# A change to a kernel

A Trainium2 kernel in raw Bass. Each change is traced through the code before it is run; then its result is given, and at the end why.

## The inputs

From the reference program:

~~~python
D_MODEL = 1024
BATCH = 1
SEQ = 512
DEPTH = 2
NSA_HEADS = 8
NSA_KV_HEADS = 2
NSA_GROUP = NSA_HEADS // NSA_KV_HEADS
HEAD_DIM = 64
ROPE_DIMS = HEAD_DIM // 4
ROPE_THETA = 500000.0
CMP_BLOCK = 32
CMP_STRIDE = 16
CMP_HIDDEN = 2 * HEAD_DIM
SLC_BLOCK = 64
SLC_TOPK = 16
WINDOW = 512
Q_BLOCK = 128
SLC_Q_CHUNK = 32
NSA_WIDTH = NSA_HEADS * HEAD_DIM
KV_WIDTH = NSA_KV_HEADS * HEAD_DIM
S5_WIDTH = 256
S5_GROUP_CH = 16
S5_GROUPS = S5_WIDTH // S5_GROUP_CH
S5_STATE = 64
N_BRANCHES = 2
N_EXPERT_GROUPS = 4
EXPERTS_PER_GROUP = 8
N_EXPERTS = N_EXPERT_GROUPS * EXPERTS_PER_GROUP
EXPERT_TOP_K = 2
EXPERT_FF = 512
MOE_BLOCK = 128
RMS_EPS = 1e-6
NEG_BIG = -1e30
IN_COLS = NSA_WIDTH + 6 * KV_WIDTH + 3 * NSA_HEADS + S5_WIDTH + N_BRANCHES * D_MODEL
kernel_name = 'hybrid_nsa_s5_hiermoe_trunk'
~~~

The reference program's inputs, by name, type and shape:

~~~text
x: float32 [1, 512, 1024]
positions: int32 [1, 512]
norm_mix: float32 [2, 1024]
norm_ffn: float32 [2, 1024]
w_in: float32 [2, 1024, 3608]
q_gain: float32 [2, 64]
k_gain: float32 [2, 64]
cmp_k_pos: float32 [2, 32, 64]
cmp_k_w1: float32 [2, 2048, 128]
cmp_k_w2: float32 [2, 128, 64]
cmp_v_pos: float32 [2, 32, 64]
cmp_v_w1: float32 [2, 2048, 128]
cmp_v_w2: float32 [2, 128, 64]
s5_a_re: float32 [2, 16, 64]
s5_a_im: float32 [2, 16, 64]
s5_log_dt: float32 [2, 16]
s5_b_re: float32 [2, 16, 64, 16]
s5_b_im: float32 [2, 16, 64, 16]
s5_c_re: float32 [2, 16, 16, 64]
s5_c_im: float32 [2, 16, 16, 64]
s5_d: float32 [2, 256]
s5_glu: float32 [2, 256, 512]
proj_nsa: float32 [2, 512, 1024]
proj_s5: float32 [2, 256, 1024]
w_out: float32 [2, 1024, 1024]
router_group: float32 [2, 1024, 4]
router_group_bias: float32 [2, 4]
router_expert: float32 [2, 1024, 32]
router_expert_bias: float32 [2, 32]
expert_gate: float32 [2, 32, 1024, 512]
expert_up: float32 [2, 32, 1024, 512]
expert_down: float32 [2, 32, 512, 1024]
~~~

## The kernel

This version passes the check below. Parts that the changes do not touch are left out, as marked.

~~~python
from contextlib import ExitStack
import numpy as np
import concourse.bass as bass
from concourse import mybir
F32 = mybir.dt.float32
I32 = mybir.dt.int32
ALU = mybir.AluOpType
ACT = mybir.ActivationFunctionType
AX = mybir.AxisListType
P = 128
D = 1024
S = 512
NT = S // P
KD = D // P
DEPTH = 2
HEADS = 8
KVH = 2
GRP = HEADS // KVH
DH = 64
HALF = 8
NCMP = 31
CSTR = 16
CBLK = 32
NST = 8
SCH = 16
NE = 32
FF = 512
KF = FF // P
CAP = 64
PAIRS = NE // 2
NR = 4 + NE
EPS = 1e-6
BIG = 1e30
SCALE = DH ** -0.5
C_Q, C_KC, C_KS, C_G, C_U, C_GA, C_GS = 0, 512, 768, 1280, 1304, 1560, 2584
CW = 256
TWO_PI = 2 * np.pi
# ... lines 38 to 40 left out
PI_MAX = 3.1415925
ROUND = 12582912.0
CHUNKS = ([("w_in", C_U, KD, CW), ("w_in", C_KC, KD, CW), ("w_in", C_Q, KD, CW), ("w_in", C_Q + CW, KD, CW),
# ... lines 44 to 47 left out
NRING = 3
SEQ = [("u", 0), ("u", 1), ("s5t", 0), ("bu", 0), ("kc", 0), ("vc", 0), ("bu", 1), ("hid", 0), ("hid", 1)]
# ... lines 50 to 57 left out
GROUPS = [s for s in SEQ if s[0] not in ("s5t", "bu", "y")]
GIDX = {g: i for i, g in enumerate(GROUPS)}
NBANK = 4
CMPB, SLC, WIN = range(3)
UNITS = [(qt, j, br) for qt in range(NT) for j in range(KVH) for br in range(3)]
def key_tiles(unit):
    qt, j, br = unit
    return 1 if br == CMPB else qt + 1
def first_tr(n):
    return sum(key_tiles(u) for u in UNITS[:n])
def trunk(nc, a, out):
    with ExitStack() as ctx:
        def sb(name, shape, dt=F32):
            return ctx.enter_context(nc.sbuf_tensor(name, shape, dt))
        sems = []
        def sem(name, layer=True):
            s = ctx.enter_context(nc.semaphore(name))
            if layer:
                sems.append(s)
            return s
# ... lines 78 to 83 left out
        KB = 256
        arena = sb("arena", [P, 130 * KB])
        def view(at_kb, *shape):
            n = int(np.prod(shape))
            v = arena[:, int(at_kb * KB):int(at_kb * KB) + n]
            names = "abcd"[:len(shape)]
            if len(shape) == 1:
                return v
            return v.rearrange(f"p ({' '.join(names)}) -> p {' '.join(names)}", **dict(zip(names, shape)))
        gate_w = [gate_a[:, :, :], view(0, KD, FF)]
        up_w = [view(16, KD, FF), view(32, KD, FF)]
        down_w = [view(48, KF, D), view(64, KF, D)]
        xrow = view(80, D)
        xg = view(88, KD, 2 * CAP)
        hid = view(97, FF)
        actT = [view(84, KF, CAP), view(85, KF, CAP)]
        silu = view(86, FF)
        yslot = view(92, D)
        ytok = [view(4 * i, D) for i in range(2 * NT)]
        ring = [view(8 * i, KD * CW) for i in range(NRING)]
        gates = view(24, 16, S)
        qn = view(56, 2, 12 * DH)
# ... lines 106 to 119 left out
        PAD = 256
# ... lines 121 to 137 left out
        ident = sb("ident", [P, P])
        causal = sb("causal", [P, P])
        before = sb("before", [P, P])
# ... lines 141 to 156 left out
        g_ffn = sb("g_ffn", [P, KD])
# ... lines 158 to 160 left out
        w_r = sb("w_r", [P, KD, NR])
# ... lines 162 to 168 left out
        stat = sb("stat", [P, 3, 4])
# ... lines 170 to 175 left out
        rscale = sb("rscale", [P, 2, GRP])
        rs = sb("rs", [P, 12, NT])
        place = sb("place", [P, 8, NT, 2])
        wnow = sb("wnow", [P, NT, 2])
        row_y = sb("row_y", [P, NT, 2], I32)
        row_tab = sb("row_tab", [P, NT, 2], I32)
        table = view(96, P).bitcast(I32)
        slot_tok = view(96.5, 1).bitcast(I32)
        MAXR = S // CAP
        h_rows = nc.dram_tensor("h_rows", (S, D), F32, kind="Internal").ap()
        y_rows = nc.dram_tensor("y_rows", (PAIRS * P, D), F32, kind="Internal").ap()
        tab_rows = nc.dram_tensor("tab_rows", (P * MAXR * PAIRS, 1), I32, kind="Internal").ap()
        cnt = sb("cnt", [P, 10])
        rounds = sb("rounds", [P, 1], I32)
        bank = ctx.enter_context(nc.psum_tensor("bank", [P, 8, 512], F32))
        x_in = sem("x_in", False)
# ... lines 192 to 201 left out
        gain_in = sem("gain_in")
        mix_in = sem("mix_in")
        norm = {}
# ... lines 205 to 242 left out
        r_member = sem("r_member")
        prefix_mm = sem("prefix_mm")
        rounds_ready = sem("rounds_ready")
        gate_in = [sem(f"gate_in{i}") for i in range(2)]
        up_in = [sem(f"up_in{i}") for i in range(2)]
        down_in = [sem(f"down_in{i}") for i in range(2)]
        gate_free = [sem(f"gate_free{i}") for i in range(2)]
        up_free = [sem(f"up_free{i}") for i in range(2)]
        down_free = [sem(f"down_free{i}") for i in range(2)]
        table_zero = sem("table_zero")
        table_out = sem("table_out")
        place_ready = sem("place_ready")
        table_put = sem("table_put")
        table_in = sem("table_in")
        h_out = sem("h_out")
        slot_copied = sem("slot_copied")
        rows_in = sem("rows_in")
        xt_done = sem("xt_done")
        xg_ready = sem("xg_ready")
        silu_done = sem("silu_done")
        act_ready = sem("act_ready")
        at_done = sem("at_done")
        at_ready = sem("at_ready")
        y_ready = sem("y_ready")
# ... lines 267 to 273 left out
        N_POOL = 13
        N_DVE_CONST = 9
        def last_use(c):
            if c < 6:
                return pj_done, GIDX[[("u", 1), ("vc", 0)][c] if c < 2 else ("tok", c, NT - 1)] + 1
            if c < 14:
                return pj_done, GIDX[("gate", 2 * (c - 6) + 1)] + 1
            if c < 17:
                return merge_mm, KD // 2 if c == 15 else KD
            return out_mm, NT * (c - 16)
        class Chain:
            def __init__(self, eng, s):
                self.eng, self.s, self.n = eng, s, 0
            def __call__(self, ins):
                ins.then_inc(self.s, 1)
                self.n += 1
                return self.n
            def sync(self, n=None):
                self.eng.wait_ge(self.s, self.n if n is None else n)
            def do(self, ins):
                self(ins)
                self.sync()
        def wait_reg(eng, s, value):
            eng.wait_ge(s, value)
            eng.sem_inc(tick, 1)
        def close_layer(eng, l):
            eng.drain().then_inc(arrived, 1)
            wait_reg(eng, cleared, l + 1)
        def lay(name, l):
            ap = a[name]
            if len(ap.shape) == 2:
                return ap[bass.ds(l, 1), :].rearrange("o n -> (o n)")
            if len(ap.shape) == 3:
                return ap[bass.ds(l, 1), :, :].rearrange("o m n -> (o m) n")
            return ap[bass.ds(l, 1), :, :, :].rearrange("o g m n -> (o g) m n")
        block = ctx.enter_context(nc.Block())
        @block.gpsimd
        def _(pool):
            n = [0]
            def step(ins):
                ins.then_inc(pool_const, 1)
                n[0] += 1
# ... lines 316 to 333 left out
            step(pool.memset(qstat[:, :, :], 1.0))
            assert n[0] == N_POOL
            with pool.Fori(0, DEPTH) as l:
                pool.wait_ge(x_mixed, 4 * NT)
                pool.memset(table, 0).then_inc(table_zero, 1)
                pool.wait_ge(table_zero, 1)
                pool.dma_start(tab_rows.rearrange("(p n) o -> p (n o)", p=P), table).then_inc(table_out, 16)
                pool.wait_ge(table_out, 16)
                pool.wait_ge(place_ready, 2)
                for t in range(NT):
                    for k in range(2):
                        pool.indirect_dma_start(tab_rows[:, :], bass.IndirectOffsetOnAxis(ap=row_tab[:, t, k:k + 1], axis=0),
                                                tok_i[:, t:t + 1], None).then_inc(table_put, 16)
                pool.wait_ge(table_put, 16 * 2 * NT)
                pool.dma_start(table, tab_rows.rearrange("(p n) o -> p (n o)", p=P)).then_inc(table_in, 16)
                pool.wait_ge(table_in, 16)
                pool.wait_ge(h_out, 16)
                pool.wait_ge(rounds_ready, 1)
                nb = pool.value_load(rounds[0:1, 0:1], min_val=1, max_val=MAXR)
                with pool.Fori(0, nb) as b:
                    with pool.Fori(0, PAIRS) as p:
                        it = b * PAIRS + p
                        wait_reg(pool, xg_ready, it * 2 + 1)
                        pool.tensor_copy(slot_tok, table[:, bass.ds(it, 1)]).then_inc(slot_copied, 1)
                        wait_reg(pool, slot_copied, it + 1)
                        pool.indirect_dma_start(xrow, None, h_rows[:, :],
                                                bass.IndirectOffsetOnAxis(ap=slot_tok, axis=0)).then_inc(rows_in, 16)
                    wait_reg(pool, y_out, b * (PAIRS * 16) + (PAIRS * 16 + 16))
                    for k in range(2):
                        for t in range(NT):
                            pool.indirect_dma_start(ytok[2 * t + k], None, y_rows[:, :],
                                                    bass.IndirectOffsetOnAxis(ap=row_y[:, t, k:k + 1], axis=0))\
                                .then_inc(y_tok[2 * t + k], 16)
                    wait_reg(pool, combined, b + 2)
                pool.dma_reset()
                wait_reg(pool, arrived, (l + 1) * 4)
                for s in sems:
                    pool.sem_clear(s)
                pool.sem_inc(cleared, 1)
        @block.sync
        def _(sp):
# ... lines 375 to 381 left out
            with sp.Fori(0, DEPTH) as l:
                def small(s, dst, src):
                    sp.dma_start(dst, src, allow_slow_non_contiguous=True).then_inc(s, 16)
                def weights(c):
                    name, col, k, n = CHUNKS[c]
                    if c >= NRING:
                        sp.wait_ge(*last_use(c - NRING))
                    dst = ring[c % NRING].rearrange("p (k n) -> p k n", k=k)
                    if name == "proj_nsa":
                        src = lay(name, l)[:, col:col + n].rearrange("(j g d) n -> j d g n", j=KVH, g=GRP)
                        for j in range(KVH):
                            for g in range(GRP):
                                sp.dma_start(dst[DH * j:DH * j + DH, g, :], src[j, :, g, :]).then_inc(ring_in[c % NRING], 16)
                    else:
                        src = lay(name, l)[:, col:col + n].rearrange("(k p) n -> p k n", p=P)
                        sp.dma_start(dst, src).then_inc(ring_in[c % NRING], 16)
                small(gain_in, g_mix[:, :], lay("norm_mix", l).rearrange("(k p) -> p k", p=P))
                small(gain_in, g_ffn[:, :], lay("norm_ffn", l).rearrange("(k p) -> p k", p=P))
                weights(0)
                for i, name in enumerate(("s5_a_re", "s5_a_im")):
                    small(s5_in, sa[:, i, :], lay(name, l).rearrange("(t g) n -> (g n) t", g=2))
                dts = lay("s5_log_dt", l).rearrange("(t g) -> g t", g=2)
                for g in range(2):
                    small(s5_in, sa[DH * g:DH * g + DH, 2, :], dts[g:g + 1, :].broadcast_to([DH, NST]))
                for i, name in enumerate(("s5_b_re", "s5_b_im")):
                    small(s5_in, sbm[:, i, :, :], lay(name, l).rearrange("(t g) n c -> (g n) t c", g=2))
# ... lines 408 to 416 left out
                for i, c in enumerate("kv"):
                    for m in range(0, CSTR, 8):
                        small(mix_in, w1[:, i, m:m + 8, :],
                              lay(f"cmp_{c}_w1", l).rearrange("(m p) n -> p m n", p=P)[:, m:m + 8, :])
                    small(mix_in, cpos[:, i, :], lay(f"cmp_{c}_pos", l).rearrange("(m e) d -> (e d) m", e=2))
                    small(mix_in, w2[:, i, :], lay(f"cmp_{c}_w2", l))
                small(mix_in, w_ng[:, :, :], lay("w_in", l)[:, C_G:C_G + 24].rearrange("(k p) n -> p k n", p=P))
                small(mix_in, q_gain[:, :], lay("q_gain", l).partition_broadcast(P))
                small(mix_in, k_gain[:, :], lay("k_gain", l).partition_broadcast(P))
                small(mix_in, w_r[:, :, 0:4], lay("router_group", l).rearrange("(k p) n -> p k n", p=P))
                small(mix_in, w_r[:, :, 4:NR], lay("router_expert", l).rearrange("(k p) n -> p k n", p=P))
                small(mix_in, b_r[:, 0:4], lay("router_group_bias", l).partition_broadcast(P))
                small(mix_in, b_r[:, 4:NR], lay("router_expert_bias", l).partition_broadcast(P))
                small(mix_in, w_glu, lay("s5_glu", l).rearrange("(k p) n -> p k n", p=P))
                for c in range(2, len(CHUNKS)):
                    weights(c)
                sp.wait_ge(norm["ffn", "h"], NT)
                sp.dma_start(h_rows.rearrange("(t p) d -> p t d", p=P), h[:, :, :]).then_inc(h_out, 16)
                def load_pair(p, it):
                    for names in (("gate", "up"), ("down",)):
                        for e, n in [(e, n) for e in range(2) for n in names]:
                            row = (l * NE + p * 2 + e)
                            dst, free, landed = {"gate": (gate_w[e], gate_free[e], gate_in[e]),
                                                 "up": (up_w[e], up_free[e], up_in[e]),
                                                 "down": (down_w[e], down_free[e], down_in[e])}[n]
                            src = a["expert_" + n][bass.ds(row, 1), :, :].rearrange("o (k p) n -> p (o k) n", p=P)
                            if it is not None:
                                wait_reg(sp, free, it)
                            sp.dma_start(dst, src).then_inc(landed, 16)
                sp.wait_ge(x_mixed, 4 * NT)
                load_pair(0, None)
                sp.wait_ge(rounds_ready, 1)
                nb = sp.value_load(rounds[0:1, 0:1], min_val=1, max_val=S // CAP)
                with sp.Fori(1, nb * PAIRS) as it:
                    wait_reg(sp, combined, it // PAIRS + 1)
                    load_pair(it % PAIRS, it)
                close_layer(sp, l)
# ... lines 454 to 456 left out
        N_MIX_IN = 16 * (8 + 1 + 2 + 2 + 2 + 1)
        def ring_count(c):
            return sum(16 * HEADS if CHUNKS[i][0] == "proj_nsa" else 16 for i in range(c % NRING, c + 1, NRING))
        @block.tensor
        def _(pe):
            def chunk(c):
                pe.wait_ge(ring_in[c % NRING], ring_count(c))
                return ring[c % NRING].rearrange("p (k n) -> p k n", k=CHUNKS[c][2])
            def turn(which):
                for t in range(NT):
                    pe.wait_ge(norm[which, "h"], t + 1)
                    for q in range(2):
                        i = 2 * t + q
                        if i >= 4:
                            pe.wait_ge(norm[which, "hT"], i - 3)
                        for k in range(4):
                            m = pe.transpose(bank[:, i % 4, P * k:P * k + P],
                                             h[:, t, P * (4 * q + k):P * (4 * q + k) + P], ident[:, :])
                        m.then_inc(norm[which, "tr"], 1)
            def mm(dst, pairs):
                for i, (w, m) in enumerate(pairs):
                    r = pe.matmul(dst, w, m, start=(i == 0), stop=(i == len(pairs) - 1))
                return r
            def group(g):
# ... lines 481 to 503 left out
                elif kind == "hid":
                    pe.wait_ge(mix_in, N_MIX_IN)
                    pe.wait_ge(pj_evac, GIDX[("vc" if g[1] else "kc", 0)] + 1)
                    for hh in range(KVH):
# ... lines 508 to 512 left out
                elif kind == "cmp":
                    pe.wait_ge(pj_evac, GIDX[("hid", g[1])] + 1)
                    for hh in range(KVH):
                        r = mm(b[0:NCMP, DH * hh:DH * hh + DH],
# ... lines 517 to 587 left out
                def turn_tile(kt):
                    c = c0 + kt
                    if c >= 2:
                        pe.wait_ge(evac_act if c % 2 == 0 else evac_dve, c // 2)
                    for g in range(GRP):
                        if kt == 0:
                            pe.wait_ge(p_ready, GRP * n + g + 1)
                        r = pe.transpose(bank[0:w, 4 + c % 2, P * g:P * g + P],
                                         prob[:, n % 2, g, P * kt:P * kt + w], ident[:, :])
                    r.then_inc(tr_done, 1)
                def add_tile(kt):
                    c = c0 + kt
                    pe.wait_ge(evac_act if c % 2 == 0 else evac_dve, c // 2 + 1)
                    v = (vcs[0:NCMP, DH * j:DH * j + DH] if br == CMPB else
                         raw[:, kt, 640 + 256 * (br - 1) + DH * j:640 + 256 * (br - 1) + DH * j + DH])
                    r = pe.matmul(bank[DH * j:DH * j + DH, 6 + u % 2, :], v, pT[0:w, c % 4, :],
                                  start=(br == CMPB), stop=(br == WIN and kt == nt - 1))
                    r.then_inc(pv_done, 1)
# ... lines 606 to 612 left out
            def merge():
                ws = chunk(14)
                for m in range(KD):
                    wa = chunk(15 + m // 4)
                    o = P * (m % 4)
                    if m >= 2:
                        pe.wait_ge(merged, m - 1)
                    mm(bank[:, 2 * (m % 2), :], [(wa[:, k, o:o + P], oT[:, k, :]) for k in range(4)])
                    r = mm(bank[:, 2 * (m % 2) + 1, :], [(ws[:, k, P * m:P * m + P], sT[:, k, :]) for k in range(2)])
                    r.then_inc(merge_mm, 1)
            def project_out():
                pe.wait_ge(merged, KD)
                for j in range(4):
                    w = chunk(17 + j)
                    for t in range(NT):
                        i = NT * j + t
                        if i >= 4:
                            pe.wait_ge(x_mixed, i - 3)
                        r = mm(bank[:, 4 + i % 4, 0:CW],
                               [(mergedT[:, k, P * t:P * t + P], w[:, k, :]) for k in range(KD)])
                        r.then_inc(out_mm, 1)
            def route():
                pe.wait_ge(norm["ffn", "hT"], 8)
                pe.wait_ge(mix_in, N_MIX_IN)
                for t in range(NT):
                    r = mm(bank[:, 4, NR * t:NR * t + NR],
# ... lines 639 to 641 left out
                for t in range(NT):
                    mm(bank[:, 5, NE * t:NE * t + NE],
                       [(ones[:, :], member[:, i, :]) for i in range(t)] + [(before[:, :], member[:, t, :])])
                r = mm(bank[:, 5, NE * NT:NE * NT + NE], [(ones[:, :], member[:, i, :]) for i in range(NT)])
                r.then_inc(prefix_mm, 1)
            def experts():
                pe.wait_ge(rounds_ready, 1)
                nb = pe.value_load(rounds[0:1, 0:1], min_val=1, max_val=S // CAP)
                with pe.Fori(0, nb) as b:
                    with pe.Fori(0, PAIRS) as p:
                        it = b * PAIRS + p
                        wait_reg(pe, rows_in, it * 16 + 16)
                        for k in range(KD):
                            r = pe.transpose(bank[:, k // 4, P * (k % 4):P * (k % 4) + P],
                                             xrow[:, P * k:P * k + P], ident[:, :])
                            if k % 4 == 3:
                                r.then_inc(xt_done, 1)
                        wait_reg(pe, xg_ready, it * 2 + 3)
                        def into(e, w, landed, free, o):
                            wait_reg(pe, landed, it * 16 + 16)
                            mm(bank[CAP * e:CAP * e + CAP, 2 + o, :],
                               [(xg[:, k, CAP * e:CAP * e + CAP], w[:, k, :]) for k in range(KD)]).then_inc(free, 1)
                        def turn_act(e):
                            wait_reg(pe, act_ready, it * 2 + (e + 1))
                            rows = slice(CAP * e, CAP * e + CAP)
                            for f in range(KF):
                                r = pe.transpose(bank[:, 6 + e, CAP * f:CAP * f + CAP], hid[rows, P * f:P * f + P],
                                                 ident[rows, rows])
                            r.then_inc(at_done, 1)
                        def down(e):
                            wait_reg(pe, at_ready, it * 2 + (e + 1))
                            wait_reg(pe, down_in[e], it * 16 + 16)
                            for half in range(2):
                                r = mm(bank[CAP * e:CAP * e + CAP, 4 + half, :],
                                       [(actT[e][:, f, :], down_w[e][:, f, 512 * half:512 * half + 512])
                                        for f in range(KF)])
                            r.then_inc(down_free[e], 1)
                        into(0, gate_w[0], gate_in[0], gate_free[0], 0)
                        into(0, up_w[0], up_in[0], up_free[0], 1)
                        into(1, gate_w[1], gate_in[1], gate_free[1], 0)
                        turn_act(0)
                        into(1, up_w[1], up_in[1], up_free[1], 1)
                        wait_reg(pe, y_ready, it + 1)
                        down(0)
                        turn_act(1)
                        down(1)
            pe.wait_ge(pool_const, N_POOL)
            pe.wait_ge(dve_const, N_DVE_CONST)
            with pe.Fori(0, DEPTH) as l:
                turn("mix")
                pe.wait_ge(norm["mix", "hT"], 8)
                for g in SEQ:
                    if g[0] in ("s5t", "bu", "y"):
# ... lines 695 to 712 left out
        def _(act):
            def sums(which):
                for t in range(NT):
                    if which == "ffn":
                        act.wait_ge(x_mixed, 3 * NT + t + 1)
                    if t:
                        act.wait_ge(norm[which, "sums"], t)
                    act.activation(junk, x[:, t, :], ACT.Square, accum_out=stat[:, 0, t:t + 1])\
                       .then_inc(norm[which, "sums"], 1)
                act.wait_ge(norm[which, "mean"], 1)
                act.activation(stat[:, 2, :], stat[:, 1, :], ACT.Sqrt).then_inc(norm[which, "root"], 1)
            def evac(g):
                i = GIDX[g]
# ... lines 726 to 742 left out
                elif kind == "hid":
                    act.activation(hb[:, g[1]:g[1] + 1], b[:, 2 * NCMP:2 * NCMP + 1], ACT.Copy).then_inc(act_chain, 1)
                    act.wait_ge(act_chain, g[1] + 1)
                    r = act.activation(gcmp[:, g[1], 0:2 * NCMP], b[:, 0:2 * NCMP], ACT.Gelu_apprx_tanh,
# ... lines 747 to 762 left out
            def exps(n):
                qt, j, br = UNITS[n]
                nk = NCMP if br == CMPB else P * (qt + 1)
                if n == 0:
                    act.wait_ge(sT_ready, 2)
                if n >= 2:
                    act.wait_ge(tr_done, first_tr(n - 1))
                for g in range(GRP):
                    act.wait_ge(max_ready, GRP * n + g + 1)
                    act.activation(prob[:, n % 2, g, 0:nk], bank[:, g, 0:nk], ACT.Exp, scale=SCALE,
                                   bias=nbias[:, n % 2, g:g + 1], accum_out=rsum[:, n % 2, g:g + 1])\
                       .then_inc(exp_done, 1)
            def evac_probs(n):
                qt, j, br = UNITS[n]
                w = NCMP if br == CMPB else P
                for kt in range(key_tiles(UNITS[n])):
# ... lines 779 to 782 left out
                    if c >= 4:
                        act.wait_ge(pv_done, c - 3)
                    act.activation(pT[0:w, c % 4, :], bank[0:w, 4, :], ACT.Copy).then_inc(evac_act, 1)
                if br == WIN:
                    act.wait_ge(pv_done, first_tr(n + 1))
# ... lines 788 to 795 left out
            with act.Fori(0, DEPTH) as l:
# ... lines 797 to 803 left out
                act.activation(s5v[:, 6, :], s5v[:, 3, :], ACT.Sin).then_inc(s5_trig, 1)
                act.wait_ge(norm["mix", "tr"], 8)
                for g in GROUPS:
                    if g == ("z", 0):
# ... lines 808 to 827 left out
                nb = act.value_load(rounds[0:1, 0:1], min_val=1, max_val=S // CAP)
                act.sem_inc(y_ready, 1)
                act.sem_inc(y_out, 16)
                with act.Fori(0, nb) as b:
                    wait_reg(act, combined, b + 1)
                    with act.Fori(0, PAIRS) as p:
                        it = b * PAIRS + p
                        for e in range(2):
                            wait_reg(act, up_free[e], it + 1)
                            rows = slice(CAP * e, CAP * e + CAP)
                            act.activation(silu[rows, :], bank[rows, 2, :], ACT.Silu).then_inc(silu_done, 1)
                            wait_reg(act, at_done, it * 2 + (e + 1))
                            act.activation(actT[e].rearrange("p a b -> p (a b)"), bank[:, 6 + e, 0:KF * CAP],
                                           ACT.Copy).then_inc(at_ready, 1)
                        wait_reg(act, down_free[1], it + 1)
                        wait_reg(act, y_out, it * 16 + 16)
                        act.activation(yslot[:, 0:512], bank[:, 4, :], ACT.Copy)
                        act.activation(yslot[:, 512:1024], bank[:, 5, :], ACT.Copy).then_inc(y_ready, 1)
                        dst = y_rows.rearrange("(i p) d -> i p d", p=P)[bass.ds(p, 1), :, :].rearrange("o p d -> (o p) d")
                        wait_reg(act, y_ready, it + 2)
                        act.dma_start(dst, yslot).then_inc(y_out, 16)
                close_layer(act, l)
        @block.vector
        def _(dve):
            TT, TS, STT = dve.tensor_tensor, dve.tensor_scalar, dve.scalar_tensor_tensor
            def bc(ap, n):
                shape = list(ap.shape)
                return ap.unsqueeze(len(shape)).broadcast_to(shape + [n])
            def mid(ap, n):
                p, m = ap.shape
                return ap.unsqueeze(1).broadcast_to([p, n, m])
            def reduce_angle(link, src, k, sin_in, cos_in, last):
                link.do(TS(k, src, 1.0 / TWO_PI, ROUND, ALU.mult, ALU.add))
                link.do(TS(k, k, ROUND, None, ALU.subtract))
                link.do(STT(sin_in, k, -PI_1, src, ALU.mult, ALU.add))
                link.do(STT(sin_in, k, -PI_2, sin_in, ALU.mult, ALU.add))
                link.do(STT(sin_in, k, -PI_3, sin_in, ALU.mult, ALU.add))
                link.do(TS(cos_in, sin_in, np.pi / 2, None, ALU.add))
                link.do(TS(k, cos_in, float(np.pi), TWO_PI, ALU.is_gt, ALU.mult))
                link.do(TT(cos_in, cos_in, k, ALU.subtract))
                TS(cos_in, cos_in, PI_MAX, -PI_MAX, ALU.min, ALU.max).then_inc(last, 1)
                TS(sin_in, sin_in, PI_MAX, -PI_MAX, ALU.min, ALU.max).then_inc(last, 1)
            for tile in (scm[:, :, :, :], bbw[:, :, :, :], scanbuf):
                dve.memset(tile, 0.0).then_inc(dve_const, 1)
# ... lines 872 to 895 left out
            with dve.Fori(0, DEPTH) as l:
                link = Chain(dve, dve_chain)
                do = link.do
                def normalise(which, gain):
                    dve.wait_ge(norm[which, "sums"], NT)
                    TS(stat[:, 1, :], stat[:, 0, :], 1.0 / D, EPS, ALU.mult, ALU.add).then_inc(norm[which, "mean"], 1)
                    dve.wait_ge(norm[which, "root"], 1)
                    do(dve.reciprocal(stat[:, 0, :], stat[:, 2, :]))
                    for t in range(NT):
                        TS(h[:, t, :], x[:, t, :], stat[:, 0, t:t + 1], None, ALU.mult).then_inc(norm[which, "h"], 1)
                    dve.wait_ge(gain_in, 32)
                    for i in range(2 * NT):
                        t, q = i // 2, i % 2
                        dve.wait_ge(norm[which, "tr"], i + 1)
                        TT(hT[:, 4 * q:4 * q + 4, P * t:P * t + P], bank[:, i % 4, :].rearrange("p (k t) -> p k t", k=4),
                           bc(gain[:, 4 * q:4 * q + 4], P), ALU.mult).then_inc(norm[which, "hT"], 1)
                normalise("mix", g_mix)
                v = lambda i: s5v[:, i, :]
# ... lines 914 to 957 left out
                def scan(T):
                    A = [scanbuf[:, 0, :], scanbuf[:, 1, :]]
                    B = [scanbuf[:, 2, :], scanbuf[:, 3, :]]
# ... lines 961 to 996 left out
                def sums_qk():
                    dve.wait_ge(pj_evac, GIDX[("ng", 0)] + 1)
                    for t in range(NT):
                        do(TT(sq[:, :], raw[:, t, :], raw[:, t, :], ALU.mult))
                        do(dve.tensor_reduce(qstat[:, 0, 16 * t:16 * t + 16],
                                             sq[:, :].rearrange("p (n d) -> p n d", d=DH), AX.X, ALU.add))
                    do(TT(sq[0:NCMP, 0:P], kcraw[0:NCMP, :], kcraw[0:NCMP, :], ALU.mult))
                    do(dve.tensor_reduce(qstat[0:NCMP, 0, 64:66],
                                         sq[0:NCMP, 0:P].rearrange("p (n d) -> p n d", d=DH), AX.X, ALU.add))
                    TS(qstat[:, 1, :], qstat[:, 0, :], 1.0 / DH, EPS, ALU.mult, ALU.add).then_inc(qk_mean, 1)
                def rope(X, n, rows, col):
                    x1, x2 = X[:, :, 0:HALF], X[:, :, HALF:2 * HALF]
                    c, s = mid(cost[rows, col, :], n), mid(sint[rows, col, :], n)
                    for i, (u, w) in enumerate(((x1, c), (x2, s), (x2, c), (x1, s))):
                        link(TT(rtmp[rows, i, 0:n, :], u, w, ALU.mult))
                    link.sync()
                    r1 = TT(x1, rtmp[rows, 0, 0:n, :], rtmp[rows, 1, 0:n, :], ALU.subtract)
                    r2 = TT(x2, rtmp[rows, 2, 0:n, :], rtmp[rows, 3, 0:n, :], ALU.add)
                    return r1, r2
                def norm_qk(t):
# ... lines 1017 to 1019 left out
                    Q = qn[:, t % 2, 0:512]
                    K = qn[:, t % 2, 512:768]
# ... lines 1022 to 1046 left out
                do(dve.reciprocal(qstat[:, 0, :], qstat[:, 2, :]))
                dve.wait_ge(mix_in, N_MIX_IN)
                for t in range(NT):
                    norm_qk(t)
# ... lines 1051 to 1059 left out
                def maxima(n):
                    qt, j, br = UNITS[n]
                    nk = NCMP if br == CMPB else P * (qt + 1)
                    for g in range(GRP):
                        dve.wait_ge(score_done, GRP * n + g + 1)
                        do(dve.tensor_reduce(nmax[:, n % 2, g:g + 1], bank[:, g, 0:nk], AX.X, ALU.max))
                        TS(nbias[:, n % 2, g:g + 1], nmax[:, n % 2, g:g + 1], -SCALE, None, ALU.mult)\
                            .then_inc(max_ready, 1)
                def weigh(n):
# ... lines 1069 to 1077 left out
                    for g in range(GRP):
                        pr = prob[:, n % 2, g, 0:nk]
                        TS(pr, pr, s[:, g:g + 1], None, ALU.mult).then_inc(p_ready, 1)
                def evac_probs(n):
                    w = NCMP if UNITS[n][2] == CMPB else P
                    for kt in range(key_tiles(UNITS[n])):
                        c = first_tr(n) + kt
                        if c % 2 == 0:
                            continue
                        dve.wait_ge(tr_done, c + 1)
                        if c >= 4:
                            dve.wait_ge(pv_done, c - 3)
                        dve.tensor_copy(pT[0:w, c % 4, :], bank[0:w, 5, :]).then_inc(evac_dve, 1)
# ... lines 1091 to 1108 left out
                dve.wait_ge(logit_mm, 1)
                dve.wait_ge(mix_in, N_MIX_IN)
                do(TT(lg[:, :, :], bank[:, 4, 0:NT * NR].rearrange("p (t n) -> p t n", n=NR),
                      mid(b_r[:, :], NT), ALU.add))
                R = lambda i, n=NE: rt[:, i, :, 0:n]
                V = lambda i: rs[:, i, :]
                def first_max(src, n, hot, top):
                    do(dve.tensor_reduce(top, src, AX.X, ALU.max))
                    do(TT(hot, src, bc(top, n), ALU.is_equal))
                    do(TT(hot, hot, mid(desc[:, 0:n], NT), ALU.mult))
                    do(dve.tensor_reduce(V(11), hot, AX.X, ALU.max))
                    do(TT(hot, mid(desc[:, 0:n], NT), bc(V(11), n), ALU.is_equal))
                gl = lg[:, :, 0:4]
                first_max(gl, 4, R(0, 4), V(0))
                TT(R(6, 4), gl, bc(V(0), 4), ALU.subtract).then_inc(r_exp_in, 1)
                dve.wait_ge(r_exp, 1)
                do(dve.tensor_reduce(V(1), R(7, 4), AX.X, ALU.add))
# ... lines 1126 to 1140 left out
                EX, RANK, ROUND_, PAIR, HALF_, IN_TAB, A_, B_ = range(8)
# ... lines 1142 to 1171 left out
                do(TS(cnt[:, 9:10], cnt[:, 9:10], 1.0, None, ALU.add))
                dve.sem_inc(xg_ready, 1)
                dve.sem_inc(combined, 1)
                dve.tensor_copy(rounds[:, :], cnt[:, 9:10]).then_inc(rounds_ready, 1)
                dve.wait_ge(rounds_ready, 1)
                nb = dve.value_load(rounds[0:1, 0:1], min_val=1, max_val=S // CAP)
                with dve.Fori(0, nb) as b:
                    with dve.Fori(0, PAIRS) as p:
                        it = b * PAIRS + p
                        for q in range(2):
                            wait_reg(dve, xt_done, it * 2 + (q + 1))
                            TT(xg[:, 4 * q:4 * q + 4, :], bank[:, q, :].rearrange("p (k c) -> p k c", k=4),
                               bc(g_ffn[:, 4 * q:4 * q + 4], P), ALU.mult).then_inc(xg_ready, 1)
                        for e in range(2):
                            wait_reg(dve, silu_done, it * 2 + (e + 1))
                            rows = slice(CAP * e, CAP * e + CAP)
                            TT(hid[rows, :], silu[rows, :], bank[rows, 3, :], ALU.mult).then_inc(act_ready, 1)
                    STT(wnow[:, :, :], place[:, ROUND_, :, :], 0.0, rs[:, 4:6, :].rearrange("p k t -> p t k"),
                        ALU.is_equal, ALU.mult).then_inc(w_round, 1)
                    wait_reg(dve, w_round, b * 2 + 1)
                    for k in range(2):
                        for t in range(NT):
                            wait_reg(dve, y_tok[2 * t + k], b * 16 + 16)
                            if k:
                                wait_reg(dve, comb_step, b * 8 + (t + 1))
                            STT(x[:, t, :], ytok[2 * t + k], wnow[:, t, k:k + 1], x[:, t, :], ALU.mult, ALU.add)\
                                .then_inc(comb_step, 1)
                    TS(place[:, ROUND_, :, :], place[:, ROUND_, :, :], 1.0, None, ALU.subtract).then_inc(w_round, 1)
                    wait_reg(dve, comb_step, b * 8 + 8)
                    wait_reg(dve, w_round, b * 2 + 2)
                    dve.sem_inc(combined, 1)
                close_layer(dve, l)
_INS = ['x', 'positions', 'norm_mix', 'norm_ffn', 'w_in', 'q_gain', 'k_gain', 'cmp_k_pos', 'cmp_k_w1', 'cmp_k_w2',
# ... lines 1205 to 1207 left out
def kernel(**inputs):
# ... lines 1209 to 1214 left out
    for name in _INS:
# ... lines 1216 to 1219 left out
        aps[name] = nc.dram_tensor(f"in_{name}", v.shape, _mybir.dt.from_np(v.dtype), kind="ExternalInput").ap()
    out = nc.dram_tensor("out_0", (1, 512, 1024), _mybir.dt.float32, kind="ExternalOutput").ap()
# ... lines 1222 to 1225 left out
~~~

## The check

Each version is built for the chip and then run in the instruction-level simulator with its race detector on. The run must end, and the outputs must be finite and agree with the reference within bounds. A version can fail by a data race, a semaphore race, a deadlock, NaN or inf, wrong values, a read of memory that it has not written, or a refusal by the build. The simulator fills memory that was never written with NaN and refuses most reads of bytes that still belong to an earlier tile.

## Change 1, to the kernel above

~~~diff
--- before.py
+++ after.py
@@ -96,7 +96,7 @@
         xrow = view(80, D)
         xg = view(88, KD, 2 * CAP)
         hid = view(97, FF)
-        actT = [view(84, KF, CAP), view(85, KF, CAP)]
+        actT = view(84, KF, P)
         silu = view(86, FF)
         yslot = view(92, D)
         ytok = [view(4 * i, D) for i in range(2 * NT)]
@@ -179,8 +179,8 @@
         wnow = sb("wnow", [P, NT, 2])
         row_y = sb("row_y", [P, NT, 2], I32)
         row_tab = sb("row_tab", [P, NT, 2], I32)
-        table = view(96, P).bitcast(I32)
-        slot_tok = view(96.5, 1).bitcast(I32)
+        table = view(96, P + 1).bitcast(I32)
+        slot_tok = view(96.75, 1).bitcast(I32)
         MAXR = S // CAP
         h_rows = nc.dram_tensor("h_rows", (S, D), F32, kind="Internal").ap()
         y_rows = nc.dram_tensor("y_rows", (PAIRS * P, D), F32, kind="Internal").ap()
@@ -246,9 +246,9 @@
         gate_in = [sem(f"gate_in{i}") for i in range(2)]
         up_in = [sem(f"up_in{i}") for i in range(2)]
         down_in = [sem(f"down_in{i}") for i in range(2)]
-        gate_free = [sem(f"gate_free{i}") for i in range(2)]
-        up_free = [sem(f"up_free{i}") for i in range(2)]
-        down_free = [sem(f"down_free{i}") for i in range(2)]
+        gate_free = sem("gate_free")
+        up_free = sem("up_free")
+        down_free = sem("down_free")
         table_zero = sem("table_zero")
         table_out = sem("table_out")
         place_ready = sem("place_ready")
@@ -337,7 +337,7 @@
                 pool.wait_ge(x_mixed, 4 * NT)
                 pool.memset(table, 0).then_inc(table_zero, 1)
                 pool.wait_ge(table_zero, 1)
-                pool.dma_start(tab_rows.rearrange("(p n) o -> p (n o)", p=P), table).then_inc(table_out, 16)
+                pool.dma_start(tab_rows.rearrange("(p n) o -> p (n o)", p=P), table[:, 0:P]).then_inc(table_out, 16)
                 pool.wait_ge(table_out, 16)
                 pool.wait_ge(place_ready, 2)
                 for t in range(NT):
@@ -345,17 +345,21 @@
                         pool.indirect_dma_start(tab_rows[:, :], bass.IndirectOffsetOnAxis(ap=row_tab[:, t, k:k + 1], axis=0),
                                                 tok_i[:, t:t + 1], None).then_inc(table_put, 16)
                 pool.wait_ge(table_put, 16 * 2 * NT)
-                pool.dma_start(table, tab_rows.rearrange("(p n) o -> p (n o)", p=P)).then_inc(table_in, 16)
+                pool.dma_start(table[:, 0:P], tab_rows.rearrange("(p n) o -> p (n o)", p=P)).then_inc(table_in, 16)
                 pool.wait_ge(table_in, 16)
                 pool.wait_ge(h_out, 16)
                 pool.wait_ge(rounds_ready, 1)
                 nb = pool.value_load(rounds[0:1, 0:1], min_val=1, max_val=MAXR)
+                pool.tensor_copy(slot_tok, table[:, 0:1]).then_inc(slot_copied, 1)
+                pool.wait_ge(slot_copied, 1)
+                pool.indirect_dma_start(xrow, None, h_rows[:, :],
+                                        bass.IndirectOffsetOnAxis(ap=slot_tok, axis=0)).then_inc(rows_in, 16)
                 with pool.Fori(0, nb) as b:
                     with pool.Fori(0, PAIRS) as p:
                         it = b * PAIRS + p
-                        wait_reg(pool, xg_ready, it * 2 + 1)
-                        pool.tensor_copy(slot_tok, table[:, bass.ds(it, 1)]).then_inc(slot_copied, 1)
-                        wait_reg(pool, slot_copied, it + 1)
+                        wait_reg(pool, xg_ready, it * 2 + 3)
+                        pool.tensor_copy(slot_tok, table[:, bass.ds(it + 1, 1)]).then_inc(slot_copied, 1)
+                        wait_reg(pool, slot_copied, it + 2)
                         pool.indirect_dma_start(xrow, None, h_rows[:, :],
                                                 bass.IndirectOffsetOnAxis(ap=slot_tok, axis=0)).then_inc(rows_in, 16)
                     wait_reg(pool, y_out, b * (PAIRS * 16) + (PAIRS * 16 + 16))
@@ -365,6 +369,7 @@
                                                     bass.IndirectOffsetOnAxis(ap=row_y[:, t, k:k + 1], axis=0))\
                                 .then_inc(y_tok[2 * t + k], 16)
                     wait_reg(pool, combined, b + 2)
+                wait_reg(pool, rows_in, nb * (PAIRS * 16) + 16)
                 pool.dma_reset()
                 wait_reg(pool, arrived, (l + 1) * 4)
                 for s in sems:
@@ -396,7 +401,7 @@
                         src = lay(name, l)[:, col:col + n].rearrange("(k p) n -> p k n", p=P)
                         sp.dma_start(dst, src).then_inc(ring_in[c % NRING], 16)
                 small(gain_in, g_mix[:, :], lay("norm_mix", l).rearrange("(k p) -> p k", p=P))
-                small(gain_in, g_ffn[:, :], lay("norm_ffn", l).rearrange("(k p) -> p k", p=P))
+                small(gain_in, g_ffn[:, :], lay("norm_ffn", l).rearrange("(p k) -> p k", p=P))
                 weights(0)
                 for i, name in enumerate(("s5_a_re", "s5_a_im")):
                     small(s5_in, sa[:, i, :], lay(name, l).rearrange("(t g) n -> (g n) t", g=2))
@@ -423,8 +428,8 @@
                 small(mix_in, w_ng[:, :, :], lay("w_in", l)[:, C_G:C_G + 24].rearrange("(k p) n -> p k n", p=P))
                 small(mix_in, q_gain[:, :], lay("q_gain", l).partition_broadcast(P))
                 small(mix_in, k_gain[:, :], lay("k_gain", l).partition_broadcast(P))
-                small(mix_in, w_r[:, :, 0:4], lay("router_group", l).rearrange("(k p) n -> p k n", p=P))
-                small(mix_in, w_r[:, :, 4:NR], lay("router_expert", l).rearrange("(k p) n -> p k n", p=P))
+                small(mix_in, w_r[:, :, 0:4], lay("router_group", l).rearrange("(p k) n -> p k n", p=P))
+                small(mix_in, w_r[:, :, 4:NR], lay("router_expert", l).rearrange("(p k) n -> p k n", p=P))
                 small(mix_in, b_r[:, 0:4], lay("router_group_bias", l).partition_broadcast(P))
                 small(mix_in, b_r[:, 4:NR], lay("router_expert_bias", l).partition_broadcast(P))
                 small(mix_in, w_glu, lay("s5_glu", l).rearrange("(k p) n -> p k n", p=P))
@@ -433,13 +438,13 @@
                 sp.wait_ge(norm["ffn", "h"], NT)
                 sp.dma_start(h_rows.rearrange("(t p) d -> p t d", p=P), h[:, :, :]).then_inc(h_out, 16)
                 def load_pair(p, it):
-                    for names in (("gate", "up"), ("down",)):
-                        for e, n in [(e, n) for e in range(2) for n in names]:
+                    for n in ("gate", "up", "down"):
+                        for e in range(2):
                             row = (l * NE + p * 2 + e)
-                            dst, free, landed = {"gate": (gate_w[e], gate_free[e], gate_in[e]),
-                                                 "up": (up_w[e], up_free[e], up_in[e]),
-                                                 "down": (down_w[e], down_free[e], down_in[e])}[n]
-                            src = a["expert_" + n][bass.ds(row, 1), :, :].rearrange("o (k p) n -> p (o k) n", p=P)
+                            dst, free, landed = {"gate": (gate_w[e], gate_free, gate_in[e]),
+                                                 "up": (up_w[e], up_free, up_in[e]),
+                                                 "down": (down_w[e], down_free, down_in[e])}[n]
+                            src = a["expert_" + n][bass.ds(row, 1), :, :].rearrange("o (p k) n -> p (o k) n", p=P)
                             if it is not None:
                                 wait_reg(sp, free, it)
                             sp.dma_start(dst, src).then_inc(landed, 16)
@@ -647,44 +652,44 @@
             def experts():
                 pe.wait_ge(rounds_ready, 1)
                 nb = pe.value_load(rounds[0:1, 0:1], min_val=1, max_val=S // CAP)
+                def turn_rows():
+                    for k in range(KD):
+                        r = pe.transpose(bank[:, k // 4, P * (k % 4):P * (k % 4) + P],
+                                         xrow[:, P * k:P * k + P], ident[:, :])
+                        if k % 4 == 3:
+                            r.then_inc(xt_done, 1)
+                def both(dst, moving, weights, n):
+                    for k in range(n):
+                        for e in range(2):
+                            r = pe.matmul(dst[CAP * e:CAP * e + CAP, :], moving[:, k, CAP * e:CAP * e + CAP],
+                                          weights[e][:, k], start=(k == 0), stop=(k == n - 1))
+                    return r
+                pe.wait_ge(rows_in, 16)
+                turn_rows()
                 with pe.Fori(0, nb) as b:
                     with pe.Fori(0, PAIRS) as p:
                         it = b * PAIRS + p
-                        wait_reg(pe, rows_in, it * 16 + 16)
-                        for k in range(KD):
-                            r = pe.transpose(bank[:, k // 4, P * (k % 4):P * (k % 4) + P],
-                                             xrow[:, P * k:P * k + P], ident[:, :])
-                            if k % 4 == 3:
-                                r.then_inc(xt_done, 1)
                         wait_reg(pe, xg_ready, it * 2 + 3)
-                        def into(e, w, landed, free, o):
-                            wait_reg(pe, landed, it * 16 + 16)
-                            mm(bank[CAP * e:CAP * e + CAP, 2 + o, :],
-                               [(xg[:, k, CAP * e:CAP * e + CAP], w[:, k, :]) for k in range(KD)]).then_inc(free, 1)
-                        def turn_act(e):
-                            wait_reg(pe, act_ready, it * 2 + (e + 1))
-                            rows = slice(CAP * e, CAP * e + CAP)
-                            for f in range(KF):
-                                r = pe.transpose(bank[:, 6 + e, CAP * f:CAP * f + CAP], hid[rows, P * f:P * f + P],
-                                                 ident[rows, rows])
-                            r.then_inc(at_done, 1)
-                        def down(e):
-                            wait_reg(pe, at_ready, it * 2 + (e + 1))
+                        for e in range(2):
+                            wait_reg(pe, gate_in[e], it * 16 + 16)
+                        both(bank[:, 2, :], xg, gate_w, KD).then_inc(gate_free, 1)
+                        for e in range(2):
+                            wait_reg(pe, up_in[e], it * 16 + 16)
+                        both(bank[:, 3, :], xg, up_w, KD).then_inc(up_free, 1)
+                        wait_reg(pe, rows_in, it * 16 + 32)
+                        turn_rows()
+                        wait_reg(pe, act_ready, it + 1)
+                        for f in range(KF):
+                            r = pe.transpose(bank[:, 6, P * f:P * f + P], hid[:, f:FF:KF], ident[:, :])
+                        r.then_inc(at_done, 1)
+                        wait_reg(pe, y_ready, it + 1)
+                        wait_reg(pe, at_ready, it + 1)
+                        for e in range(2):
                             wait_reg(pe, down_in[e], it * 16 + 16)
-                            for half in range(2):
-                                r = mm(bank[CAP * e:CAP * e + CAP, 4 + half, :],
-                                       [(actT[e][:, f, :], down_w[e][:, f, 512 * half:512 * half + 512])
-                                        for f in range(KF)])
-                            r.then_inc(down_free[e], 1)
-                        into(0, gate_w[0], gate_in[0], gate_free[0], 0)
-                        into(0, up_w[0], up_in[0], up_free[0], 1)
-                        into(1, gate_w[1], gate_in[1], gate_free[1], 0)
-                        turn_act(0)
-                        into(1, up_w[1], up_in[1], up_free[1], 1)
-                        wait_reg(pe, y_ready, it + 1)
-                        down(0)
-                        turn_act(1)
-                        down(1)
+                        for half in range(2):
+                            cols = slice(512 * half, 512 * half + 512)
+                            r = both(bank[:, 4 + half, :], actT, [w[:, :, cols] for w in down_w], KF)
+                        r.then_inc(down_free, 1)
             pe.wait_ge(pool_const, N_POOL)
             pe.wait_ge(dve_const, N_DVE_CONST)
             with pe.Fori(0, DEPTH) as l:
@@ -832,14 +837,11 @@
                     wait_reg(act, combined, b + 1)
                     with act.Fori(0, PAIRS) as p:
                         it = b * PAIRS + p
-                        for e in range(2):
-                            wait_reg(act, up_free[e], it + 1)
-                            rows = slice(CAP * e, CAP * e + CAP)
-                            act.activation(silu[rows, :], bank[rows, 2, :], ACT.Silu).then_inc(silu_done, 1)
-                            wait_reg(act, at_done, it * 2 + (e + 1))
-                            act.activation(actT[e].rearrange("p a b -> p (a b)"), bank[:, 6 + e, 0:KF * CAP],
-                                           ACT.Copy).then_inc(at_ready, 1)
-                        wait_reg(act, down_free[1], it + 1)
+                        wait_reg(act, gate_free, it + 1)
+                        act.activation(silu, bank[:, 2, :], ACT.Silu).then_inc(silu_done, 1)
+                        wait_reg(act, at_done, it + 1)
+                        act.activation(actT.rearrange("p a b -> p (a b)"), bank[:, 6, :], ACT.Copy).then_inc(at_ready, 1)
+                        wait_reg(act, down_free, it + 1)
                         wait_reg(act, y_out, it * 16 + 16)
                         act.activation(yslot[:, 0:512], bank[:, 4, :], ACT.Copy)
                         act.activation(yslot[:, 512:1024], bank[:, 5, :], ACT.Copy).then_inc(y_ready, 1)
@@ -902,7 +904,11 @@
                     dve.wait_ge(norm[which, "root"], 1)
                     do(dve.reciprocal(stat[:, 0, :], stat[:, 2, :]))
                     for t in range(NT):
-                        TS(h[:, t, :], x[:, t, :], stat[:, 0, t:t + 1], None, ALU.mult).then_inc(norm[which, "h"], 1)
+                        src = x[:, t, :]
+                        if which == "ffn":
+                            src = src.rearrange("p (q k) -> p k q", k=KD)
+                        TS(h[:, t, :].rearrange("p (k q) -> p k q", k=KD) if which == "ffn" else h[:, t, :],
+                           src, stat[:, 0, t:t + 1], None, ALU.mult).then_inc(norm[which, "h"], 1)
                     dve.wait_ge(gain_in, 32)
                     for i in range(2 * NT):
                         t, q = i // 2, i % 2
@@ -1175,17 +1181,21 @@
                 dve.tensor_copy(rounds[:, :], cnt[:, 9:10]).then_inc(rounds_ready, 1)
                 dve.wait_ge(rounds_ready, 1)
                 nb = dve.value_load(rounds[0:1, 0:1], min_val=1, max_val=S // CAP)
+                def gain_rows(q):
+                    TT(xg[:, 4 * q:4 * q + 4, :], bank[:, q, :].rearrange("p (k c) -> p k c", k=4),
+                       bc(g_ffn[:, 4 * q:4 * q + 4], P), ALU.mult).then_inc(xg_ready, 1)
+                for q in range(2):
+                    dve.wait_ge(xt_done, q + 1)
+                    gain_rows(q)
                 with dve.Fori(0, nb) as b:
                     with dve.Fori(0, PAIRS) as p:
                         it = b * PAIRS + p
+                        wait_reg(dve, silu_done, it + 1)
+                        wait_reg(dve, up_free, it + 1)
+                        TT(hid, silu, bank[:, 3, :], ALU.mult).then_inc(act_ready, 1)
                         for q in range(2):
-                            wait_reg(dve, xt_done, it * 2 + (q + 1))
-                            TT(xg[:, 4 * q:4 * q + 4, :], bank[:, q, :].rearrange("p (k c) -> p k c", k=4),
-                               bc(g_ffn[:, 4 * q:4 * q + 4], P), ALU.mult).then_inc(xg_ready, 1)
-                        for e in range(2):
-                            wait_reg(dve, silu_done, it * 2 + (e + 1))
-                            rows = slice(CAP * e, CAP * e + CAP)
-                            TT(hid[rows, :], silu[rows, :], bank[rows, 3, :], ALU.mult).then_inc(act_ready, 1)
+                            wait_reg(dve, xt_done, it * 2 + (q + 3))
+                            gain_rows(q)
                     STT(wnow[:, :, :], place[:, ROUND_, :, :], 0.0, rs[:, 4:6, :].rearrange("p k t -> p t k"),
                         ALU.is_equal, ALU.mult).then_inc(w_round, 1)
                     wait_reg(dve, w_round, b * 2 + 1)
~~~

### Trace

1. The diff, in order.
- `actT` becomes one [P, 4, 128] view. `table` gets 129 columns and `slot_tok` moves to 96.75.
- `gate_free`, `up_free` and `down_free` become single semaphores.
- Pool slices `table[:, 0:P]` in its DMAs, gathers pair 0 before the loop, gathers it+1 inside it, and waits on `rows_in` at the end.
- `g_ffn`, `w_r` and the expert weights load as `(p k)`. SP orders them gate, up, down.
- PE gains `turn_rows` (banks 0, 1) and `both` (banks 2 to 5), and transposes strided `hid` into bank 6.
- ACT does one silu and one actT copy per pair.
- DVE writes the ffn `h` permuted, runs `gain_rows` ahead, and does one `hid` product.

2. Arena, in KB: xrow 80-84, actT 84-86 (512 words), silu 86-88, xg 88-92, yslot 92-96. `table` takes 129 words from word 24576 to 24704, `slot_tok` is word 24768, and hid starts at 24832. All are disjoint. The old actT pair also ended at 86.

3. Does `table[:, bass.ds(it + 1, 1)]` run out? With nb = 8, the last it is 127 and column 128 is read. The memset covers all 129 columns and the reload touches only 0 to 127, so column 128 is a written zero. With nb = 1, column 16 is read from the reloaded table. Token 0 is a valid row of `h_rows`, written before `h_out` reaches 16. Both cases are in bounds.

4. Feature permutation. `h[:, t, :]` is viewed `p (k q) -> p k q` and receives x viewed `p (q k) -> p k q`, both [128, 8, 128], so column 128k+q holds feature 8q+k. Transposing block k puts feature 8p+k on partition p. `g_ffn[p, k]`, `w_r[p, k]`, gate and up rows are all 8p+k. For down, `hid[:, f:FF:KF]` at f = 3 picks 3, 7, ..., 511, which is 128 columns. Partition p holds 4p+f, and `down_w[p, f]` is row 4p+f. Output columns are not permuted, so adding y to x stays in natural order. `mix` keeps its old layout. Part of route is left out, but a consistent relabelling of the contraction does not alter its sum.

5. Is the weight AP legal? `"o (p k) n -> p (o k) n"` merges o of size 1 with k. Before, o's stride (1024·512) equalled 8 times k's stride. Now k's stride is 512, so the merge depends on the unit dimension being ignored. The pattern denotes a representable address set. No printed line shows the builder refusing it; this remains a small build risk.

6. Are the interleaved groups sound? For k = 0, e = 0 starts on partitions 0-63 and e = 1 on 64-127 of the same bank. The Trainium skill's PSUM page states that `first_mm` clears the bank only on the 32-partition quadrants written, so quadrants 0-1 and 2-3 are independent. Each output is 512 fp32, one bank. The contraction uses all rows, so the row tile is the same, and different column tiles may share a bank. `weights[e][:, k]` is [128, 512]. The sums survive.

7. Prologue counts. DVE adds 1 to `xg_ready` and only later signals `rounds_ready`. Pool passes `h_out` and `rounds_ready`, copies column 0 (`slot_copied` = 1), and gathers (`rows_in` = 16). PE waits 16, and `turn_rows` takes `xt_done` to 2. DVE waits 1 then 2, and takes `xg_ready` to 3. The old first gather's `xg_ready` requirement was already met at that point, so the earlier reuse of xrow and banks 0-1 is no more exposed.

8. it = 0. Pool waits `xg_ready` 3, so both transposes of xrow have finished, as has the gather that read `slot_tok`. It overwrites `slot_tok`, waits `slot_copied` 2 and gathers to 32. PE waits `xg_ready` 3, runs gate and up, waits `rows_in` 32, and turns into banks 0-1, whose readers are covered by that same 3. DVE waits `silu_done` 1 and `up_free` 1, forms hid, waits `xt_done` 3 and 4, and writes xg. Can it overwrite xg under the up matmuls? `up_free` 1 precedes, and the PE page of the Trainium skill says matmuls complete in program order. `xg_ready` becomes 5 = 2·1+3.

9. it = 15 and 127. Pool waits 33 and gathers to 16·17 = 272; PE's threshold is 15·16+32 = 272. At 127 the values are 257 and 2064, and the final Pool wait with nb = 8 is 8·256+16 = 2064. Every gather is counted, and each is issued after its predecessor landed and was consumed, so no mixed completions satisfy a threshold.

10. Reuse of the other buffers:
- Bank 2, it+1: PE has waited `act_ready` it+1, which follows silu. The same wait covers DVE's bank 3 read.
- silu: ACT passes `at_done` it+1 first, which follows `act_ready`.
- hid: DVE needs `silu_done` it+2, issued by ACT after `at_done` it+1.
- Bank 6: PE waited `at_ready` it+1 before its next transposes.
- actT: ACT waited `down_free` it+1 before the next copy.
- Banks 4-5: `y_ready` starts at 1, and PE waits it+1.

Concurrent PE and DVE work on banks 0 and 1 is split by the two `xt_done` increments; ACT's bank 2 read runs beside PE on bank 3.

11. Weights. SP waits a free count of it, meaning pair it-1 is finished; the last matmul of `both` carries the increment after both experts. PE waits each landing semaphore at 16·it+16 before consuming it. One DMA per landing semaphore is in flight.

12. Cycle at a round boundary? At it = 15 the prefetch does not need `combined`: Pool issues gather 16 before waiting `y_out` 272. PE completes down, ACT stores y, `y_out` reaches 16+256 = 272, Pool gathers ytok (0-32 KB), DVE combines and `combined` becomes 2. SP and ACT then start round 1 at 2. ytok overlaps weights only, and not xrow or xg holding the prefetch. The chain moves.

13. Layer close. The extra gather is awaited by Pool and PE, the extra turns by DVE, and every engine drains before `arrived`. Clears therefore follow every increment, and `dma_reset` follows `rows_in` in full. The merged semaphores are still registered in `sems`.

14. No fault is found. The riskiest new access is the xg overwrite by the early `gain_rows`, closed by `wait_reg(dve, up_free, it + 1)`. The xrow overwrite is closed by Pool's `xg_ready` wait at it·2+3. The residual doubt is the unit-dimension merge in step 5. The forecast is a pass.

Verdict before the run: it passes the check (chance of passing: 86 in 100).

### Result

The version passed the check. It also gave the right result on a Trainium2 chip.

## Why change 1 passed

A near version failed with a data race:

~~~text
RaceCondition: Single-core race (core 0)
WRITE(arena) without proper synchronization with prior op READ(arena) which is PE instruction #1216, but this WRITE is only synchronized with PE instructions through #1215. The current op is SDMA packets on SWDGE queue 0 (qPoolDynamic) engines 0,1,2,3,4,5,6,7,8,9,10,11,12,13,14,15 (#11 on engine 0).
Prior Instruction I-2474 :  PE Matmult out=[dt.float32@bank_set+512:[[4096, 128], [1, 128]]] in=[dt.float32@ident_set:[[128, 128], [1, 128]], dt.float32@arena_set+20992:[[33280, 128], [1, 128]]] start_tensor_calc=True stop_tensor_calc=True is_transpose=True tile_size=(128, 128) tile_position=(0, 0) 
[cut]
~~~

From that version to this one:

~~~diff
--- before.py
+++ after.py
@@ -358,5 +358,5 @@
                     with pool.Fori(0, PAIRS) as p:
                         it = b * PAIRS + p
-                        wait_reg(pool, xg_ready, it * 2 + 2)
+                        wait_reg(pool, xg_ready, it * 2 + 3)
                         pool.tensor_copy(slot_tok, table[:, bass.ds(it + 1, 1)]).then_inc(slot_copied, 1)
                         wait_reg(pool, slot_copied, it + 2)
~~~

The prefetch into the single `xrow` buffer is where this could most easily have broken. Pool gathers pair it+1 while pair it is still running. The line that keeps it right is `wait_reg(pool, xg_ready, it * 2 + 3)`.

In the code, `xg_ready` starts at 1 and each `gain_rows` adds 1. The first `gain_rows` waits for the `xt_done` increment on transpose k = 3, the second for the one on k = 7. At it = 0, a value of 3 therefore means that all eight transposes have finished reading `xrow`. A value of 2 covers only the first four.

The near version waited for `it * 2 + 2`, and its message fits exactly. The write comes from SWDGE packets, synchronised with PE only through #1215. The unprotected read, #1216, is a transpose from `arena_set+20992` into `bank_set+512`. `xrow` starts at word 80·256 = 20480, so 20992 is word 512 of it: k = 4, the first transpose into bank 1. Instruction #1215 is then likely k = 3, which carries the first increment.

The deciding rule comes from the code and the message: a buffer that another engine reads may be refilled only after a wait that covers its last reader. The other new overwrite, `xg`, is held by `wait_reg(dve, up_free, it + 1)`, since the increment is on the last up matmul.

The trace in hindsight. The forecast was right. Step 8 decided it: the wait for 3 covers every read of `xrow`.

Step 5, "Now k's stride is 512", holds for gate and up; for down it is 1024, and the old ratio there was 4, not 8.

Step 8, "both transposes of xrow": there are eight, with two increments.

Step 13, "every engine drains before `arrived`": Pool does not call `close_layer`; it waits for four arrivals. The printed `close_layer` calls are SP, ACT and DVE, so PE's part rested on left-out lines. Step 4 also leaned on left-out parts of route.

The result settles the doubt of step 5: the build accepts the merge with the unit dimension.

To carry over. When a load into a single buffer is moved ahead of its consumer, count which semaphore value stands for the last read of that buffer, especially where the reader signals in halves, and check that the refill waits for that value.
